# A change to a kernel

A Trainium2 kernel in raw Bass. Each change is traced through the code before it is run; then its result is given, and at the end why.

## The inputs

From the reference program:

~~~python
D_MODEL = 1024
BATCH = 1
SEQ = 256
DEPTH = 2
HEAD_DIM = 64
N_RET = 6
N_NSA = 6
N_KV = 2
HPG = N_NSA // N_KV
N_GM = 4
GM_DIM = 64
RET_W = N_RET * HEAD_DIM
NSA_W = N_NSA * HEAD_DIM
GM_W = N_GM * GM_DIM
MIX_W = RET_W + NSA_W + GM_W
RET_CHUNK = 128
CMP_LEN = 32
CMP_STRIDE = 16
SEL_BLOCK = 64
N_SEL = 16
WINDOW = 512
Q_BLOCK = 128
GM_CHUNK = 128
N_BUCKETS = 32
MAX_DISTANCE = 128
ROPE_THETA = 10000.0
D_FF = -(-8 * D_MODEL // (3 * 256)) * 256
SPLIT_SIZES = (RET_W, RET_W, RET_W, RET_W, NSA_W, 3 * 2 * N_KV * HEAD_DIM, 3 * N_NSA, 2 * GM_W)
IN_W = sum(SPLIT_SIZES)
EPS = 1e-6
BIG = 1e9
NEG = -1e30
N_EVEN = (DEPTH + 1) // 2
N_ODD = DEPTH // 2
HGRN_DIM = D_MODEL // 2
HGRN_HEAD_DIM = 128
HGRN_HEADS = HGRN_DIM // HGRN_HEAD_DIM
HGRN_CHUNK = 64
S5_DIM = D_MODEL - HGRN_DIM
S5_GROUP = 16
S5_GROUPS = S5_DIM // S5_GROUP
S5_STATE = 64
S5_DT_MIN = 1e-3
S5_DT_MAX = 1e-1
EVEN_IN = 4 * HGRN_DIM + S5_DIM
MLA_HEADS = 8
MLA_Q_RANK = 384
MLA_KV_RANK = 256
CONV_W = 3
def setup_inputs(seed=0):
    out = dict(first_inputs(seed))
    for name, value in second_inputs(seed + 1).items():
        if name != "x":
            out[name + "_2"] = value
    return out
def setup_inputs(seed=0):
    import zlib
    import numpy as np
    out = dict(_drawn_inputs(seed))
    spreads = {}
    factors = {'nsa_q_gain': 8.0,
     'nsa_k_gain': 8.0,
     'gm_b': 5.1,
     'norm_mix_g_2': 3.899,
     'norm_ffn_g_2': 3.883,
     'final_norm_g_2': 8.285,
     'hgrn_norm_g_2': 8.0,
     's5_a_re_2': 64.0,
     's5_a_im_2': 47.624,
     's5_log_dt_2': 50.2,
     's5_b_re_2': 64.0,
     's5_b_im_2': 64.0,
     's5_c_re_2': 64.0,
     's5_c_im_2': 64.0,
     's5_b_glu_2': 25.153,
     'mla_q_norm_g_2': 8.0,
     'mla_kv_norm_g_2': 8.0,
     'ffn_conv_b_2': 5.701}
    for name, (base, spread) in spreads.items():
        noise = np.random.default_rng([zlib.crc32(name.encode()), seed]).standard_normal(out[name].shape)
        drawn = base * np.exp(spread * noise) if base else spread * noise
        out[name] = __import__('jax').numpy.asarray(drawn.astype(out[name].dtype))
    for name, factor in factors.items():
        out[name] = (out[name] * factor).astype(out[name].dtype)
    return out
~~~

## The kernel

This version passes the check below. Parts that the changes do not touch are left out, as marked.

~~~python
from contextlib import ExitStack
import numpy as np
import concourse.bass as bass
from concourse import mybir
F32 = mybir.dt.float32
F32R = mybir.dt.float32r
I32 = mybir.dt.int32
ALU = mybir.AluOpType
ACT = mybir.ActivationFunctionType
AX_X = mybir.AxisListType.X
P = 128
T = 256
NT = T // P
D = 1024
KC = D // P
DEPTH = 2
HD = 64
NH = 6
HPG = 3
RET_W = NH * HD
IN_W = 3218
O_RQ, O_RK, O_RV, O_RG = 0, RET_W, 2 * RET_W, 3 * RET_W
O_NQ = 4 * RET_W
O_KV = O_NQ + RET_W
O_NG = O_KV + 768
O_GM = O_NG + 18
GM_W = 256
NCMP = 15
CMP_LEN, CMP_STRIDE = 32, 16
FF = 2816
FC = FF // P
FSTEP = 2
NSTEP = FC // FSTEP
LAG = 3
COLS = 512
EPS = 1e-6
NEG = -1e30
NBUCKET = 32
LINE = 512
HG = 4
HC = 64
NCH = T // HC
SD = 512
ST = 16
MH = 8
MQ, MKV, MR, MN, MV = 384, 256, 64, 128, 128
MQK = MN + MR
TWO_PI = 2.0 * np.pi
MAGIC = 12582912.0
CW1 = 6.28125
CW2 = float(np.float32(0.0019350051879882812))
CW3 = float(TWO_PI - CW1 - CW2)
PI_SAFE = 3.1415925
def shape_constants():
# ... lines 55 to 82 left out
    return {
        "const_ident": ident, "const_triu": triu, "const_tri64": tri64, "const_causal": causal,
        "const_rope": rope, "const_decay": decay, "const_onehot": onehot, "const_cmask": cmask,
        "const_gmask": gmask, "const_freq": np.tile(freq[None], (P, 1)),
    }
class Counts:
    def __init__(self):
        self.own, self.others = {}, {}
    def made(self, sem):
        self.own[sem.name] = self.own.get(sem.name, 0) + 1
        return self.own[sem.name]
    def next(self, sem, n=1):
        self.others[sem.name] = self.others.get(sem.name, 0) + n
        return self.others[sem.name]
class Banks:
    def __init__(self, tensor, full, free):
        self.t, self.full, self.free, self.at, self.n = tensor, full, free, {}, 0
    def turn(self):
        return self.free[self.n % len(self.free)], self.n // len(self.free)
    def fill(self, name):
        self.at[name] = self.n
        self.n += 1
        return self.bank(name)
    def bank(self, name):
        return self.t[:, self.at[name] % len(self.full), :]
    def fills(self, name):
        return self.full[self.at[name] % len(self.full)], 1
    def filled(self, name):
        return self.full[self.at[name] % len(self.full)], self.at[name] // len(self.full) + 1
    def frees(self, name):
        return self.free[self.at[name] % len(self.free)], 1
    def freed(self, name):
        return self.free[self.at[name] % len(self.free)], self.at[name] // len(self.free) + 1
class Weights:
    def __init__(self, raw, pairs, landed, low, manifest):
        self.raw, self.pairs, self.landed, self.low, self.manifest = raw, pairs, landed, low, manifest
        self.pieces = []
        self.split = []
        self.count = [0] * len(landed)
    def size(self, name):
        return self.manifest[name][0]
    def load(self, name):
        slot = len(self.pieces) % len(self.landed)
        self.count[slot] += 16 * len(self.manifest[name][1])
        self.pieces.append([name, slot, self.count[slot], None])
        return self.landed[slot], self.count[slot]
    def plain(self):
        name, slot = self.pieces[-1][:2]
        return self.raw[:, slot, 0:self.size(name)]
    def release(self, sem, value):
        self.pieces[-1][3] = (sem, value)
    def parts(self, name):
        self.load(name)
        self.split.append([len(self.pieces) - 1, None])
        self.release(self.low, len(self.split))
        return self.low, len(self.split)
    def pair(self, k=-1):
        k = k % len(self.split)
        n = self.size(self.pieces[self.split[k][0]][0])
        return [self.pairs[:, k % self.pairs.shape[1], h, 0:n] for h in range(2)]
    def used(self, sem, value):
        self.split[-1][1] = (sem, value)
    def source(self, k):
        name, slot = self.pieces[self.split[k][0]][:2]
        return self.raw[:, slot, 0:self.size(name)]
    def loaded(self, k):
        name, slot, value, _ = self.pieces[self.split[k][0]]
        return self.landed[slot], value
    def emptied(self, k):
        return self.split[k - self.pairs.shape[1]][1]
def build(nc, a, out):
    ctx = ExitStack()
    with ctx:
        def sb(name, shape, dt=F32):
            return ctx.enter_context(nc.sbuf_tensor(name, shape, dt))
        def sem(name):
            return ctx.enter_context(nc.semaphore(name))
        bias_line = nc.dram_tensor("bias_line", [NH, P, LINE], F32, kind="Internal")
        x = sb("x", [P, NT, D])
        rows = sb("rows", [P, NT, D])
        hTh = sb("hTh", [P, KC, T], F32R)
        hTl = sb("hTl", [P, KC, T], F32R)
        NRAW, NPAIR, PIECE = 3, 3, 2048
# ... lines 166 to 175 left out
        NVEC = 97
# ... lines 177 to 188 left out
        hidh = sb("hidh", [P, 4, T], F32R)
        hidl = sb("hidl", [P, 4, T], F32R)
        ARENA = 21888
        arena = sb("arena", [P, ARENA])
        class Carve:
            def __init__(self):
                self.at = 0
            def __call__(self, pattern=None, n=0, rows=P, **dims):
                v = arena[0:rows, self.at:self.at + n]
                self.at += n
                assert self.at <= ARENA, self.at
                return v.rearrange(pattern, **dims) if pattern else v
# ... lines 201 to 294 left out
        accum = ctx.enter_context(nc.psum_tensor("accum", [P, 4, COLS], F32))
        work = ctx.enter_context(nc.psum_tensor("work", [P, 4, COLS], F32))
        acc = Banks(accum, [sem(f"acc_full{i}") for i in range(4)], [sem(f"acc_free{i}") for i in range(4)])
        wk = Banks(work, [sem(f"work_full{i}") for i in range(4)], [sem(f"work_free{i}") for i in range(4)])
        man = {}
        def piece(name, w, n, pattern="p (c n) -> p c n", **dims):
            man[name] = (n, [(lambda s: s.rearrange(pattern, **dims), w)])
        def panel(name, w, k, cols):
            c0, c1_ = cols
            n, kc = c1_ - c0, k // P
            v = w[:, c0:c1_].rearrange("(c p) n -> p c n", p=P)
            per = min(kc, PIECE // n)
            for h in range(0, kc, per):
                piece((name, h // per), v[:, h:h + per, :], per * n, c=per)
        def ffn_panels(tag, w_in, w_out):
            wv = w_in.rearrange("(c p) n -> p c n", p=P)
            dv = w_out.rearrange("(c p) n -> p c n", p=P)
            for f in range(FC):
                man["gu", tag, f] = (PIECE, [
                    (lambda s, h=h: s.rearrange("p (c h n) -> p c h n", c=KC, h=2)[:, :, h, :],
                     wv[:, :, h * FF + f * P:h * FF + (f + 1) * P]) for h in range(2)])
            for j in range(NSTEP):
                piece(("dn", tag, j), dv[:, j * FSTEP:(j + 1) * FSTEP, :], PIECE, c=FSTEP)
        IN_COLS = [(c, min(c + COLS, IN_W)) for c in range(0, IN_W, COLS)]
        OUT_COLS = [(0, COLS), (COLS, D)]
# ... lines 320 to 337 left out
        ODD_COLS = [(0, 512), (512, 704)]
# ... lines 339 to 359 left out
        S = {n: sem(n) for n in names}
        W = Weights(wraw, wpair, [sem(f"raw_in{i}") for i in range(NRAW)], S["w_low"], man)
        VECTORS = []
        P1 = [(onehot, a["const_onehot"]), (relb[0:NBUCKET, :], a["rel_bias"])]
        TABLES = [(rope[:], a["const_rope"]),
                  (triu[:], a["const_triu"]), (tri64[:], a["const_tri64"]), (causal[:], a["const_causal"]), (cmask[:], a["const_cmask"]),
                  (gmask[:], a["const_gmask"]), (freq[:], a["const_freq"])]
        def vec(at, n, src, slot=0):
            (P1 if slot else VECTORS).append((vraw[at:at + n, slot, :], src))
# ... lines 369 to 400 left out
        def _(pe):
# ... lines 402 to 404 left out
            def turn_rows(n, src, blocks):
                for t in range(NT):
                    for q in range(blocks // 4):
                        pe.wait_ge(*wk.turn())
                        b = wk.fill(("T", n, t, q))
                        for k in range(4):
                            c = (4 * q + k) * P
                            i = tr(b[:, k * P:(k + 1) * P], src[:, t, c:c + P], ident[:])
                        i.then_inc(*wk.fills(("T", n, t, q)))
            def mm3(dst, still, move, start, stop):
                mm(dst, still[0], move[0], start=start, stop=False)
                mm(dst, still[0], move[1], start=False, stop=False)
                return mm(dst, still[1], move[0], start=False, stop=stop)
            def hT_at(c, tokens):
                return hTh[:, c, tokens], hTl[:, c, tokens]
            used = [0]
            def piece_used(i):
                i.then_inc(S["piece_used"], 1)
                used[0] += 1
                W.used(S["piece_used"], used[0])
            def rows_by(name, width):
                b = []
                for t in range(NT):
                    pe.wait_ge(*acc.turn())
                    b.append(acc.fill(name + (t,)))
                per = min(KC, PIECE // width)
                for u in range(KC // per):
                    pe.wait_ge(*W.parts((name, u)))
                    w = [m.rearrange("p (c n) -> p c n", c=per) for m in W.pair()]
                    for t in range(NT):
                        for k in range(per):
                            c = u * per + k
                            i = mm3(b[t][:, 0:width], hT_at(c, slice(t * P, (t + 1) * P)), [m[:, k, :] for m in w], c == 0, c == KC - 1)
                        if u == KC // per - 1:
                            i.then_inc(*acc.fills(name + (t,)))
                    if u < KC // per - 1:
                        piece_used(i)
                    else:
                        W.used(*acc.filled(name + (NT - 1,)))
            def hT_of(n):
                for t in range(NT):
                    pe.wait_ge(S["normed"], ln.next(S["normed"]))
                    for q in range(KC // 4):
                        pe.wait_ge(*wk.turn())
                        b = wk.fill(("T", n, t, q))
                        for k in range(4):
                            c = (4 * q + k) * P
                            i = mm(b[:, k * P:(k + 1) * P], x[:, t, c:c + P], diag[:, t, :], start=True, stop=True)
                        i.then_inc(*wk.fills(("T", n, t, q)))
                pe.wait_ge(S["hT_ready"], ln.next(S["hT_ready"], 4))
            def out_product(l):
                for g in range(2):
                    rows_by(("out", l, g), COLS)
            def ffn(n, tag):
                hT_of(n)
                y = []
                for q in range(4):
                    pe.wait_ge(*acc.turn())
                    y.append(acc.fill(("y", tag, q)))
                def gate_up(f):
                    pe.wait_ge(*wk.turn())
                    b = wk.fill(("gu", tag, f))
                    pe.wait_ge(*W.parts(("gu", tag, f)))
                    w = [m.rearrange("p (c h n) -> p c h n", c=KC, h=2) for m in W.pair()]
                    for h in range(2):
                        for c in range(KC):
                            i = mm3(b[:, h * T:(h + 1) * T], [m[:, c, h, :] for m in w], hT_at(c, slice(0, T)), c == 0, c == KC - 1)
                    i.then_inc(*wk.fills(("gu", tag, f)))
                    W.used(*wk.filled(("gu", tag, f)))
                def down(s):
                    pe.wait_ge(*W.parts(("dn", tag, s)))
                    w = [m.rearrange("p (c n) -> p c n", c=FSTEP) for m in W.pair()]
                    pe.wait_ge(S["hid_ready"], ln.next(S["hid_ready"], FSTEP))
                    for t in range(NT):
                        x_ = slice(t * P, (t + 1) * P)
                        for k in range(FSTEP):
                            f = FSTEP * s + k
                            for h in range(2):
                                i = mm3(y[2 * t + h], (hidh[:, f % 4, x_], hidl[:, f % 4, x_]), [m[:, k, h * COLS:(h + 1) * COLS] for m in w],
                                        f == 0, f == FC - 1)
                                if f == FC - 1:
                                    i.then_inc(*acc.fills(("y", tag, 2 * t + h)))
                    if s < NSTEP - 1:
                        i.then_inc(S["down_done"], 1)
                        W.used(S["down_done"], (NSTEP - 1) * tag + s + 1)
                    else:
                        W.used(*acc.filled(("y", tag, 3)))
                for s in range(NSTEP):
                    for f in range(FSTEP * s, FSTEP * s + FSTEP):
                        gate_up(f)
                    if s >= 1:
                        down(s - 1)
                down(NSTEP - 1)
            pe.wait_ge(S["ident_in"], 16)
            pe.wait_ge(S["vectors_in"], 16 * len(VECTORS))
            pe.wait_ge(*wk.turn())
            b = wk.fill(("vec", 0))
            tr(b[:, 0:NVEC], vraw[0:NVEC, 0, :], ident[0:NVEC, 0:NVEC]).then_inc(*wk.fills(("vec", 0)))
            def other_vectors():
                pe.wait_ge(S["params_in"], 16 * len(P1))
                pe.wait_ge(S["setup_ready"], ln.next(S["setup_ready"]))
                for k in (1, 2):
                    pe.wait_ge(*wk.turn())
                    b = wk.fill(("vec", k))
                    tr(b[:, 0:88], vraw[0:88, k, :], ident[0:88, 0:88]).then_inc(*wk.fills(("vec", k)))
                pe.wait_ge(*wk.turn())
                b = wk.fill(("pe",))
                tr(b[0:HD, 0:P], peraw, ident[:]).then_inc(*wk.fills(("pe",)))
                pe.wait_ge(*wk.turn())
                b = wk.fill(("line",))
                mm(b[0:NH, :], relb[:], onehot, start=True, stop=True).then_inc(*wk.fills(("line",)))
            for l in range(DEPTH):
                hT_of(("mix", l))
                if l == 0:
                    other_vectors()
                def in_panel(g):
                    rows_by(("in", l, g), IN_COLS[g][1] - IN_COLS[g][0])
                def ret_score(h):
                    pe.wait_ge(*wk.turn())
                    b = wk.fill(("rs", l, h))
                    r = slice(HD * (h % 2), HD * (h % 2) + HD)
                    mm(b[:, 0:T], kTr[r, h // 2, 0:P], qTr[r, h // 2, :], start=True, stop=True)
                    mm(b[:, T:T + P], kTr[r, h // 2, P:T], qTr[r, h // 2, P:T], start=True, stop=True).then_inc(*wk.fills(("rs", l, h)))
                for g in (3, 4, 5):
                    in_panel(g)
                pe.wait_ge(*acc.freed(("in", l, 4, NT - 1)))
                for j in range(2):
                    pe.wait_ge(*wk.turn())
                    b = wk.fill(("aT", l, j))
                    for g in range(2):
                        for t in range(NT):
# ... lines 536 to 628 left out
                for g in range(4):
                    i = mm(b[:, g * P:(g + 1) * P].rearrange("p (t n) -> p t n", t=NT), wsT[:, g, :],
                           vn[:, :, g * HD:(g + 1) * HD], start=True, stop=True)
                i.then_inc(*acc.fills(("gm", l)))
                steps = [(t, h) for t in range(NT) for h in range(NH)]
                banks = {}
                def score(n):
                    t, h = steps[n]
                    g, q = h // HPG, h % HPG
                    r = slice(HD * g, HD * g + HD)
                    K = P * (t + 1)
                    pe.wait_ge(*wk.turn())
                    b = wk.fill(("s", l, n))
                    for br in range(2):
                        i = mm(b[:, br * T:br * T + K], qTn[r, q, t * P:(t + 1) * P], kTn[r, br, 0:K], start=True, stop=True)
                    i.then_inc(*wk.fills(("s", l, n)))
                def turn_probs(n):
                    t, h = steps[n]
                    pe.wait_ge(S["probs_ready"], ln.next(S["probs_ready"]))
                    pe.wait_ge(*wk.turn())
                    b = wk.fill(("pT", l, n))
                    for br in range(2):
                        for k in range(t + 1):
                            c = (br * (t + 1) + k) * P
                            i = tr(b[:, c:c + P], probs[n % 4][:, br * T + k * P:br * T + (k + 1) * P], ident[:])
                    i.then_inc(*wk.fills(("pT", l, n)))
                def weigh(n):
                    t, h = steps[n]
                    if h == 0:
                        for br in range(3):
                            pe.wait_ge(*acc.turn())
                            banks[br] = acc.fill(("no", l, t, br))
                        if t == 0:
                            pe.wait_ge(*wk.freed(("pcT", l, 2)))
                    g = h // HPG
                    e = slice(h * HD, (h + 1) * HD)
                    i = mm(banks[0][:, e], pcT[0:NCMP, t * NH + h, :], kc[0:NCMP, P + g * HD:P + (g + 1) * HD], start=True, stop=True)
                    if h == NH - 1:
                        i.then_inc(*acc.fills(("no", l, t, 0)))
                    pe.wait_ge(*wk.freed(("pT", l, n)))
# ... lines 669 to 713 left out
            def even_panel(g):
# ... lines 715 to 717 left out
                for q in range(2):
                    pe.wait_ge(*acc.turn())
                    b = acc.fill(("even", g, q))
                    pe.wait_ge(*W.parts((("even", g), q)))
                    w = [m.rearrange("p (c n) -> p c n", c=KC) for m in W.pair()]
                    for k in range(2):
# ... lines 724 to 772 left out
            for q in range(5):
                if q < 4:
                    for k in range(4):
                        pe.wait_ge(*wk.turn())
                        j = wk.n % 4
                        b = wk.fill(("bu", q, j))
                        r = slice(32 * j, 32 * j + 32)
                        mm(b[:, 0:T], bbT[r, 0, q, :], uT[r, q, :], start=True, stop=True, tile_position=(32 * j, 0))
                        mm(b[:, T:2 * T], bbT[r, 1, q, :], uT[r, q, :], start=True, stop=True, tile_position=(32 * j, 0)).then_inc(*wk.fills(("bu", q, j)))
                if q == 2:
                    pe.wait_ge(S["mixed"], ln.next(S["mixed"]))
                    for t in range(NT):
                        pe.wait_ge(*wk.turn())
                        b = wk.fill(("eT", t))
                        for h in range(HG):
                            i = tr(b[:, h * P:(h + 1) * P], rows[:, t, h * P:(h + 1) * P], ident[:])
                        i.then_inc(*wk.fills(("eT", t)))
                if q:
                    cz, sz, cw, sw = turns[(q - 1) % 2]
                    pe.wait_ge(S["states_ready"], ln.next(S["states_ready"], 2 if q < 4 else 1))
                    if q == 4:
                        pe.wait_ge(S["last_turned"], 1)
                    pe.wait_ge(*acc.turn())
                    b = acc.fill(("sy", q - 1))
                    for j in range(4):
                        r = slice(32 * j, 32 * j + 32)
                        mm(b[r, 0:T], cT[:, 0, q - 1, r], cz[:, j, :], start=True, stop=False)
                        mm(b[r, 0:T], cT[:, 1, q - 1, r], sz[:, j, :], start=False, stop=False)
                        mm(b[r, 0:T], cT[:, 1, q - 1, r], cw[:, j, :], start=False, stop=False)
                        i = mm(b[r, 0:T], cT[:, 2, q - 1, r], sw[:, j, :], start=False, stop=True)
                    i.then_inc(*acc.fills(("sy", q - 1)))
            pe.wait_ge(*W.load(("glu", 0)))
            w = W.plain().rearrange("p (c n) -> p c n", c=4)
            b = []
            for o in range(4):
                pe.wait_ge(*wk.turn())
                b.append(wk.fill(("glu", o)))
            for c in range(4):
                pe.wait_ge(S["s5_z"], ln.next(S["s5_z"]))
                for o in range(4):
                    i = mm(b[o][:, 0:T], w[:, c, o * P:(o + 1) * P], zT[:, c, :], start=(c == 0), stop=(c == 3))
                    if c == 3:
# ... lines 815 to 877 left out
            pe.wait_ge(*wk.freed(("qrT", NT - 1)))
            for q in range(4):
                pe.wait_ge(*acc.freed(("qn", q)))
                pe.wait_ge(*acc.freed(("kn", q)))
                pe.wait_ge(*acc.freed(("v", q % 2, q // 2)))
            steps = [(t, h) for t in range(NT) for h in range(MH)]
            for n in range(len(steps) + LAG + 1):
                if n < len(steps):
                    t, h = steps[n]
                    K = P * (t + 1)
                    r = slice(HD * (h % 2), HD * (h % 2) + HD)
                    pe.wait_ge(*wk.turn())
                    b = wk.fill(("ms", n))
                    mm(b[:, 0:K], qnT[:, h, t * P:(t + 1) * P], knT[:, h, 0:K], start=True, stop=False)
                    mm(b[:, 0:K], qrT[r, h // 2, t * P:(t + 1) * P], krT[r, 0:K], start=False, stop=True).then_inc(*wk.fills(("ms", n)))
                if LAG <= n < len(steps) + LAG:
                    m = n - LAG
                    t, h = steps[m]
                    pe.wait_ge(S["m_norm"], ln.next(S["m_norm"]))
                    pe.wait_ge(*wk.turn())
                    b = wk.fill(("mpT", m))
                    for k in range(t + 1):
                        i = tr(b[:, k * P:(k + 1) * P], mp[:, m % 4, k * P:(k + 1) * P], ident[:])
                    i.then_inc(*wk.fills(("mpT", m)))
                if n > LAG:
                    m = n - LAG - 1
                    t, h = steps[m]
                    if h % 4 == 0:
                        pe.wait_ge(*acc.turn())
                        b2 = acc.fill(("mo", t, h // 4))
                    pe.wait_ge(*wk.freed(("mpT", m)))
                    for k in range(t + 1):
                        i = mm(b2[:, (h % 4) * P:(h % 4 + 1) * P], vt[:, k, h * MV:(h + 1) * MV], mpT[:, m % 4, k * P:(k + 1) * P],
                               start=(k == 0), stop=(k == t))
                    if h % 4 == 3:
                        i.then_inc(*acc.fills(("mo", t, h // 4)))
                    else:
                        i.then_inc(S["m_pv"], 1)
            for t in range(NT):
                for q in range(2):
# ... lines 918 to 921 left out
        def _(act):
            ln, own = Counts(), S["act_chain"]
            fn = nc.scalar.activation
            def norm(after):
                for t in range(NT):
                    act.wait_ge(*after(t))
                    fn(rows[:, t, :], x[:, t, :], ACT.Square, accum_out=ss[:, t:t + 1]).then_inc(S["norm_sums"], 1)
            highs = [0]
            def split_high(n):
                for k in range(highs[0], min(highs[0] + n, len(W.split))):
                    act.wait_ge(*W.loaded(k))
                    if k >= NPAIR:
                        act.wait_ge(*W.emptied(k))
                    fn(W.pair(k)[0], W.source(k), ACT.Copy).then_inc(S["w_high"], 1)
                    highs[0] = k + 1
            def hT_high(n, t, q):
                act.wait_ge(*wk.freed(("T", n, t, q)))
                fn(hTh[:, 4 * q:4 * q + 4, t * P:(t + 1) * P], stage[:, q, :].rearrange("p (k n) -> p k n", k=4), ACT.Copy).then_inc(S["hT_high"], 1)
            def normed_high(n):
                for t in range(NT):
                    for q in range(2):
                        hT_high(n, t, q)
                split_high(1)
            def mixed_high(l):
                for t in range(NT):
                    for q in range(2):
                        act.wait_ge(*wk.filled(("T", ("mixed", l), t, q)))
                        b = wk.bank(("T", ("mixed", l), t, q)).rearrange("p (k n) -> p k n", k=4)
                        fn(hTh[:, 4 * q:4 * q + 4, t * P:(t + 1) * P], b, ACT.Copy).then_inc(S["hT_high"], 1)
            def s5_steps(s):
                if s == 2:
# ... lines 953 to 965 left out
            def ffn(n, tag):
                normed_high(n)
                v = vecs[:, tag - 1, :] if tag >= 2 else None
                for s in range(NSTEP):
                    chunks = range(FSTEP * s, FSTEP * s + FSTEP)
                    if tag == DEPTH - 1:
                        s5_steps(s)
                    split_high(1)
                    for f in chunks:
                        act.wait_ge(*wk.filled(("gu", tag, f)))
                        b = wk.bank(("gu", tag, f))
                        if f >= 4:
                            act.wait_ge(S["hid_ready"], FC * tag + f - 3)
                        if tag < 2:
                            fn(sg[:, f % 4, :], b[:, 0:T], ACT.Silu).then_inc(S["act_silu"], 1)
                        else:
                            fn(sg[:, f % 4, :], b[:, 0:T], ACT.Identity, scale=v[:, 44 + f:45 + f], bias=v[:, 66 + f:67 + f]).then_inc(S["conv_in"], 1)
                    if tag >= 2:
                        for f in chunks:
                            act.wait_ge(S["conv_done"], ln.next(S["conv_done"]))
                            fn(sg[:, f % 4, :], sg[:, f % 4, :], ACT.Silu).then_inc(S["act_silu"], 1)
                    split_high(1)
                    for f in chunks:
                        act.wait_ge(*wk.freed(("gu", tag, f)))
                        if s >= 2:
                            act.wait_ge(S["down_done"], (NSTEP - 1) * tag + s - 1)
                        fn(hidh[:, f % 4, :], sg[:, f % 4, :], ACT.Copy).then_inc(S["hid_high"], 1)
                    if s:
                        split_high(1)
            act.dma_start(ident[:], a["const_ident"]).then_inc(S["ident_in"], 16)
            for dst, src in VECTORS:
                act.dma_start(dst, src, allow_slow_non_contiguous=True).then_inc(S["vectors_in"], 16)
            norm(lambda t: (S["x_in"], 16))
            for dst, src in P1:
                act.dma_start(dst, src, allow_slow_non_contiguous=True).then_inc(S["params_in"], 16)
            split_high(NPAIR - 1)
            def line_out():
                act.wait_ge(*wk.filled(("line",)))
                b = wk.bank(("line",))
                fn(line, b[0:NH, :], ACT.Copy).then_inc(*wk.frees(("line",)))
                act.wait_ge(*wk.freed(("line",)))
                act.dma_start(bias_line.ap(), line.unsqueeze(1).to_broadcast([NH, P, LINE])).then_inc(S["line_out"], 16)
                act.wait_ge(S["lb_arg"], ln.next(S["lb_arg"]))
                fn(lbt[:, 0:8], lbt[:, 0:8], ACT.Exp).then_inc(S["lb_exp"], 1)
            for l in range(DEPTH):
# ... lines 1011 to 1015 left out
                for n, g in enumerate((3, 4, 5, 0, 1, 2, 6)):
# ... lines 1017 to 1046 left out
                    if g == 2:
                        for t in range(NT):
                            for k, dst in enumerate((qTr, kTr)):
                                act.wait_ge(*wk.filled(("rT", l, t, k)))
                                b = wk.bank(("rT", l, t, k))
                                fn(dst[:, :, t * P:(t + 1) * P], b[:, 0:384].rearrange("p (b n) -> p b n", b=3), ACT.Copy).then_inc(*wk.frees(("rT", l, t, k)))
                split_high(1)
                act.wait_ge(*acc.freed(("in", l, 6, NT - 1)))
# ... lines 1055 to 1063 left out
                def exps(n):
                    t, h = n // NH, n % NH
                    K = P * (t + 1)
                    act.wait_ge(S["scores_ready"], ln.next(S["scores_ready"]))
                    for br in range(2):
                        s = probs[n % 4][:, br * T:br * T + K]
                        i = fn(s, s, ACT.Exp, bias=nmax[:, 2 * (n % 4) + br:2 * (n % 4) + br + 1], accum_out=lsum[:, t, h, 1 + br:2 + br])
                    i.then_inc(S["probs_ready"], 1)
                def probsT(n):
                    t = n // NH
                    w = 2 * (t + 1) * P
                    m = n - 3
                    if n >= 3 and m % NH < NH - 1:
                        act.wait_ge(S["pv_done"], (NH - 1) * (NT * l + m // NH) + m % NH + 1)
                    elif n >= 3:
                        act.wait_ge(*acc.filled(("no", l, m // NH, 2)))
                    act.wait_ge(*wk.filled(("pT", l, n)))
                    b = wk.bank(("pT", l, n))
                    fn(pT[:, n % 3, 0:w], b[:, 0:w], ACT.Copy).then_inc(*wk.frees(("pT", l, n)))
# ... lines 1083 to 1096 left out
                if l == DEPTH - 1:
                    act.wait_ge(S["mixed"], ln.next(S["mixed"], DEPTH))
                    for dst, src in P2:
                        act.dma_start(dst, src, allow_slow_non_contiguous=True).then_inc(S["s5_params_in"], 16)
                norm(lambda t: acc.freed(("out", l, 1, t)))
                ffn(("ffn", l), l)
            norm(lambda t: acc.freed(("y", 1, 2 * t + 1)))
            normed_high(("mix", 2))
            for n, g in enumerate((1, 0, 2, 3, 4)):
                split_high(1)
                for q in range(2):
# ... lines 1108 to 1111 left out
                    elif g in (0, 4):
                        dst = qTe if g == 0 else uT
                        fn(dst[:, 2 * q:2 * q + 2, :].rearrange("p h n -> p (h n)"), b, ACT.Copy).then_inc(*acc.frees(("even", g, q)))
                    else:
                        fn(eg[:, q, (g - 2) * 512:(g - 1) * 512], b, ACT.Copy).then_inc(*acc.frees(("even", g, q)))
# ... lines 1117 to 1135 left out
            for t in range(NT):
                act.wait_ge(*wk.freed(("eT", t)))
                fn(hTh[:, 0:4, t * P:(t + 1) * P], stage[:, t, :].rearrange("p (k n) -> p k n", k=4), ACT.Copy).then_inc(S["hT_high"], 1)
            for q in range(4):
                act.wait_ge(*acc.freed(("sy", q)))
                fn(zT[:, q, :], uT[:, q, :], ACT.Gelu_apprx_tanh).then_inc(S["s5_z"], 1)
            for o in range(4):
                act.wait_ge(*wk.filled(("glu", o)))
                fn(qTe[:, o, :], wk.bank(("glu", o))[:, 0:T], ACT.Tanh, scale=0.5, bias=small2[:, 8 + o:9 + o]).then_inc(*wk.frees(("glu", o)))
            for q in range(2):
                act.wait_ge(S["z_gated"], ln.next(S["z_gated"]))
                fn(hTh[:, 4 + 2 * q:6 + 2 * q, :], zT[:, 2 * q:2 * q + 2, :], ACT.Copy, scale=0.5).then_inc(S["hT_high"], 1)
            split_high(4)
            norm(lambda t: acc.freed(("out", 2, 1, t)))
# ... lines 1150 to 1185 left out
            for n in range(NT * MH + LAG):
                if n < NT * MH:
                    K = P * (n // MH + 1)
# ... lines 1189 to 1192 left out
                if n >= LAG:
                    m = n - LAG
                    K = P * (m // MH + 1)
# ... lines 1196 to 1205 left out
            for t in range(NT):
                for q in range(2):
                    act.wait_ge(*acc.filled(("mo", t, q)))
                    b = acc.bank(("mo", t, q)).rearrange("p (k n) -> p k n", k=4)
                    fn(hTh[:, 4 * q:4 * q + 4, t * P:(t + 1) * P], b, ACT.Copy).then_inc(S["hT_high"], 1)
            split_high(3)
            norm(lambda t: acc.freed(("out", 3, 1, t)))
# ... lines 1213 to 1215 left out
        def _(pool):
# ... lines 1217 to 1223 left out
            pool.wait_ge(S["setup_ready"], ln.made(S["setup_ready"]))
            def inverse_root(parts, c0, n, width, sem_):
                ts(rs[0:parts, c0:c0 + n], ss[0:parts, c0:c0 + n], 1.0 / width, EPS, ALU.mult, ALU.add).then_inc(own, 1)
                pool.wait_ge(own, ln.made(own))
                tt(rs[0:parts, c0:c0 + n], rs[0:parts, c0:c0 + n], mhalf[0:parts, 0:n], ALU.pow).then_inc(sem_, 1)
                pool.wait_ge(sem_, ln.made(sem_))
            def norm():
                for t in range(NT):
                    pool.wait_ge(S["norm_sums"], ln.next(S["norm_sums"]))
                    inverse_root(P, t, 1, D, S["norm_scale"])
            def heads(c0, n, width, parts=P):
                pool.wait_ge(S["head_sums"], ln.next(S["head_sums"]))
                inverse_root(parts, c0, n, width, S["head_scale"])
            def s5_tables():
                K = lambda k: prm[:, k, :]
# ... lines 1239 to 1297 left out
                def each(ap, n):
                    return ap.unsqueeze(2).to_broadcast([ap.shape[0], ST, n])
# ... lines 1300 to 1314 left out
                while n < T:
                    A, B = etmp[0][:, :, 0:n], etmp[1][:, :, 0:n]
# ... lines 1317 to 1350 left out
            for q in range(4):
                co, si = cosT[:, 4 * q:4 * q + 4, :], sinT[:, 4 * q:4 * q + 4, :]
                A, B, C, E_ = turns[q % 2]
# ... lines 1354 to 1369 left out
        def _(dve):
# ... lines 1371 to 1373 left out
            def over(ap, n):
                return ap.unsqueeze(len(ap.shape)).to_broadcast(list(ap.shape) + [n])
            def across(ap, at, n):
                s = list(ap.shape)
                return ap.unsqueeze(at).to_broadcast(s[:at] + [n] + s[at:])
            lows = [0]
            def split_low(n):
                for k in range(lows[0], min(lows[0] + n, len(W.split))):
                    dve.wait_ge(S["w_high"], k + 1)
                    hi, lo = W.pair(k)
                    tt(lo, W.source(k), hi, ALU.subtract).then_inc(S["w_low"], 1)
                    lows[0] = k + 1
            def into_hT(n, gain):
                def low(t, q):
                    c = (slice(None), slice(4 * q, 4 * q + 4), slice(t * P, (t + 1) * P))
                    dve.wait_ge(S["hT_high"], ln.next(S["hT_high"]))
                    tt(hTl[c], stage[:, q, :].rearrange("p (k n) -> p k n", k=4), hTh[c], ALU.subtract).then_inc(S["hT_ready"], 1)
                for t in range(NT):
                    dve.wait_ge(S["norm_scale"], ln.next(S["norm_scale"]))
                    ts(diag[:, t, :], ident[:], rs[:, t:t + 1], None, ALU.mult).then_inc(S["normed"], 1)
                for t in range(NT):
                    for q in range(2):
# ... lines 1396 to 1405 left out
            def mixed_low(l):
                for t in range(NT):
                    for q in range(2):
                        c = (slice(None), slice(4 * q, 4 * q + 4), slice(t * P, (t + 1) * P))
                        b = wk.bank(("T", ("mixed", l), t, q)).rearrange("p (k n) -> p k n", k=4)
                        dve.wait_ge(S["hT_high"], ln.next(S["hT_high"]))
                        tt(hTl[c], b, hTh[c], ALU.subtract).then_inc(*wk.frees(("T", ("mixed", l), t, q)))
            def add_out(tag):
                for t in range(NT):
                    for g in range(2):
                        name = "y", tag, 2 * t + g
                        dve.wait_ge(*acc.filled(name))
                        xs = x[:, t, g * COLS:(g + 1) * COLS]
                        tt(xs, xs, acc.bank(name), ALU.add).then_inc(*acc.frees(name))
            def add_mix(l, g):
                for t in range(NT):
                    dve.wait_ge(*acc.filled(("out", l, g, t)))
                    xs = x[:, t, g * COLS:(g + 1) * COLS]
                    tt(xs, xs, acc.bank(("out", l, g, t)), ALU.add).then_inc(*acc.frees(("out", l, g, t)))
            def ffn(n, tag, gain):
                into_hT(n, gain)
                w = vecs[:, tag - 1, :] if tag >= 2 else None
                for s in range(NSTEP):
                    chunks = range(FSTEP * s, FSTEP * s + FSTEP)
                    split_low(1)
                    if tag >= 2:
                        for f in chunks:
                            c, b = sg[:, f % 4, :], wk.bank(("gu", tag, f))
                            dve.wait_ge(S["conv_in"], ln.next(S["conv_in"]))
                            stt(c[:, 1:T], b[:, 0:T - 1], w[:, 22 + f:23 + f], c[:, 1:T], ALU.mult, ALU.add).then_inc(own, 1)
                            dve.wait_ge(own, ln.made(own))
                            stt(c[:, 2:T], b[:, 0:T - 2], w[:, f:f + 1], c[:, 2:T], ALU.mult, ALU.add).then_inc(S["conv_done"], 1)
                    for f in chunks:
                        b = wk.bank(("gu", tag, f))
                        dve.wait_ge(S["act_silu"], ln.next(S["act_silu"]))
                        tt(sg[:, f % 4, :], sg[:, f % 4, :], b[:, T:2 * T], ALU.mult).then_inc(*wk.frees(("gu", tag, f)))
                    split_low(1)
                    for f in chunks:
                        dve.wait_ge(S["hid_high"], ln.next(S["hid_high"]))
                        tt(hidl[:, f % 4, :], sg[:, f % 4, :], hidh[:, f % 4, :], ALU.subtract).then_inc(S["hid_ready"], 1)
                    if s:
                        split_low(1)
                add_out(tag)
            def rotate(src, cos, sin, heads, tmp):
                lo, hi = src[:, :, :, 0:32], src[:, :, :, 32:64]
                c, s = across(cos, 2, heads), across(sin, 2, heads)
                tmp = [tmp[k].rearrange("p (t h d) -> p t h d", t=NT, h=heads) for k in range(4)]
                for k, (p_, q_) in enumerate(((lo, c), (hi, s), (hi, c), (lo, s))):
                    tt(tmp[k], p_, q_, ALU.mult).then_inc(own, 1)
                    dve.wait_ge(own, ln.made(own))
                tt(lo, tmp[0], tmp[1], ALU.subtract).then_inc(own, 1)
                dve.wait_ge(own, ln.made(own))
                tt(hi, tmp[2], tmp[3], ALU.add).then_inc(own, 1)
                dve.wait_ge(own, ln.made(own))
            def combine(l, t):
                dve.wait_ge(S["probs_ready"], NT * NH * l + NH * (t + 1))
                v.reciprocal(lsum[:, t], lsum[:, t]).then_inc(own, 1)
                dve.wait_ge(own, ln.made(own))
# ... lines 1464 to 1466 left out
                for br in range(3):
# ... lines 1468 to 1472 left out
                    if br:
                        to = S["mixed"] if t and br == 2 else own
                        tt(dst, dst, o, ALU.add).then_inc(to, 1)
                        dve.wait_ge(to, ln.made(to))
            dve.wait_ge(S["ident_in"], 16)
# ... lines 1478 to 1480 left out
            def other_vectors():
                for k in (1, 2):
                    dve.wait_ge(*wk.filled(("vec", k)))
                    v.tensor_copy(vecs[:, k, 0:88], wk.bank(("vec", k))[:, 0:88]).then_inc(*wk.frees(("vec", k)))
                dve.wait_ge(*wk.filled(("pe",)))
                b = wk.bank(("pe",))
                v.tensor_copy(peT[:].rearrange("p j k -> p (j k)"), b[0:HD, 0:P]).then_inc(*wk.frees(("pe",)))
                dve.wait_ge(*wk.freed(("pe",)))
                l0, l1 = vecs[:, 0, V_LB:V_LB + 4], vecs[:, 0, V_LB + 4:V_LB + 8]
                tt(lbt[:, 8:12], l0, l1, ALU.max).then_inc(own, 1)
                dve.wait_ge(own, ln.made(own))
                tt(lbt[:, 0:4], l0, lbt[:, 8:12], ALU.subtract).then_inc(own, 1)
                dve.wait_ge(own, ln.made(own))
                tt(lbt[:, 4:8], l1, lbt[:, 8:12], ALU.subtract).then_inc(S["lb_arg"], 1)
                dve.wait_ge(S["lb_arg"], ln.made(S["lb_arg"]))
                dve.wait_ge(S["lb_exp"], ln.next(S["lb_exp"]))
                tt(lbt[:, 12:16], lbt[:, 0:4], lbt[:, 4:8], ALU.add).then_inc(own, 1)
                dve.wait_ge(own, ln.made(own))
                v.reciprocal(lbt[:, 12:16], lbt[:, 12:16]).then_inc(own, 1)
                dve.wait_ge(own, ln.made(own))
                tt(lbt[:, 8:12], lbt[:, 0:4], lbt[:, 12:16], ALU.mult).then_inc(own, 1)
                dve.wait_ge(own, ln.made(own))
                ts(lbt[:, 12:16], lbt[:, 8:12], -0.5, 0.5, ALU.mult, ALU.add).then_inc(own, 1)
                dve.wait_ge(own, ln.made(own))
                tt(lbt[:, 8:12], lbt[:, 8:12], lbt[:, 12:16], ALU.add).then_inc(own, 1)
                dve.wait_ge(own, ln.made(own))
            split_low(1)
            for l in range(DEPTH):
# ... lines 1509 to 1556 left out
                def decay_scores(heads_):
                    for h in heads_:
                        dve.wait_ge(*wk.filled(("rs", l, h)))
                        b = wk.bank(("rs", l, h))
                        if h >= 4:
                            dve.wait_ge(S["ret_mixed"], (NH - 1) * l + h - 3)
                        tt(sT[:, h % 4, 0:T], b[:, 0:T], decay[:, h, :], ALU.mult)
                        tt(sT[:, h % 4, T:T + P], b[:, T:T + P], decay[:, h, 0:P], ALU.mult).then_inc(*wk.frees(("rs", l, h)))
# ... lines 1565 to 1635 left out
                for n in range(NT * NH):
                    t, h = n // NH, n % NH
                    K = P * (t + 1)
# ... lines 1639 to 1644 left out
                    dve.wait_ge(*wk.freed(("s", l, n)))
                    v.tensor_reduce(nmax[:, 2 * (n % 4):2 * (n % 4) + 2], s, AX_X, ALU.max, negate=True).then_inc(S["scores_ready"], 1)
                    if n == 1:
                        dve.wait_ge(*acc.filled(("gm", l)))
# ... lines 1649 to 1682 left out
            for r in range(2):
                for key_, dst in (("bbT", bbT), ("cT", cT)):
                    dve.wait_ge(*wk.filled((key_, r)))
                    b = wk.bank((key_, r))
                    if key_ == "cT" and r == 0:
                        ts(cT[:, 2].rearrange("p i n -> p (i n)"), b, -1.0, None, ALU.mult).then_inc(own, 1)
                        dve.wait_ge(own, ln.made(own))
                    v.tensor_copy(dst[:, r].rearrange("p i n -> p (i n)"), b).then_inc(*wk.frees((key_, r)))
                    dve.wait_ge(*wk.freed((key_, r)))
            into_hT(("mix", 2), V_MIX2)
# ... lines 1693 to 1771 left out
            def s5_rows(q):
                dve.wait_ge(*acc.filled(("sy", q)))
                b = acc.bank(("sy", q))
                stt(uT[:, q, :], uT[:, q, :], vecs[:, 0, V_SD + q:V_SD + q + 1], b[:, 0:T], ALU.mult, ALU.add).then_inc(*acc.frees(("sy", q)))
            for q in range(4):
                co, si = cosT[:, 4 * q:4 * q + 4, :], sinT[:, 4 * q:4 * q + 4, :]
                A, B, C, E_ = turns[q % 2]
# ... lines 1779 to 1806 left out
                if q == 3:
                    for t in range(NT):
                        c = (slice(None), slice(0, 4), slice(t * P, (t + 1) * P))
                        dve.wait_ge(S["hT_high"], ln.next(S["hT_high"]))
                        tt(hTl[c], stage[:, t, :].rearrange("p (k n) -> p k n", k=4), hTh[c], ALU.subtract).then_inc(S["hT_ready"], 1)
                        dve.wait_ge(S["hT_ready"], ln.made(S["hT_ready"]))
            dve.wait_ge(S["scanned"], 8)
# ... lines 1814 to 1823 left out
            for q in range(2):
                h, c = slice(2 * q, 2 * q + 2), slice(4 + 2 * q, 6 + 2 * q)
                dve.wait_ge(S["hT_high"], ln.next(S["hT_high"]))
                stt(hTl[:, c, :], zT[:, h], 0.5, hTh[:, c, :], ALU.mult, ALU.subtract).then_inc(S["hT_ready"], 1)
                dve.wait_ge(S["hT_ready"], ln.made(S["hT_ready"]))
            split_low(3)
# ... lines 1830 to 1887 left out
            for n in range(NT * MH + 1):
                if n < NT * MH:
                    K = P * (n // MH + 1)
# ... lines 1891 to 1896 left out
                    dve.wait_ge(*wk.freed(("ms", n)))
                    v.tensor_reduce(mst[:, n:n + 1], s_, AX_X, ALU.max, negate=True).then_inc(S["m_scores"], 1)
                if n >= 1:
                    m = n - 1
                    K = P * (m // MH + 1)
                    dve.wait_ge(S["m_probs"], ln.next(S["m_probs"]))
                    v.reciprocal(mst[:, 32 + m:33 + m], mst[:, 16 + m:17 + m]).then_inc(own, 1)
                    dve.wait_ge(own, ln.made(own))
                    ts(mp[:, m % 4, 0:K], mp[:, m % 4, 0:K], mst[:, 32 + m:33 + m], None, ALU.mult).then_inc(S["m_norm"], 1)
                if n in (6, 8, 10):
                    split_low(1)
            for t in range(NT):
                for q in range(2):
                    c = (slice(None), slice(4 * q, 4 * q + 4), slice(t * P, (t + 1) * P))
                    b = acc.bank(("mo", t, q)).rearrange("p (k n) -> p k n", k=4)
                    dve.wait_ge(S["hT_high"], ln.next(S["hT_high"]))
                    tt(hTl[c], b, hTh[c], ALU.subtract).then_inc(*acc.frees(("mo", t, q)))
            split_low(2)
            add_mix(3, 0)
# ... lines 1916 to 1923 left out
        def _(sp):
            xv = a["x"].rearrange("b (t p) d -> p (b t) d", p=P)
            sp.dma_start(x[:], xv).then_inc(S["x_in"], 16)
            for k, (name, slot, _, _) in enumerate(W.pieces):
                if k == NRAW:
                    for dst, src in TABLES:
                        sp.dma_start(dst, src, allow_slow_non_contiguous=True).then_inc(S["tables_in"], 16)
                if k >= NRAW:
                    sp.wait_ge(*W.pieces[k - NRAW][3])
# ... lines 1933 to 1940 left out
_INS = """x attn_norm w_in w_out nsa_q_gain nsa_k_gain cmp_pe cmp_w1 cmp_w2 gm_ws gm_b ffn_norm w_gate_up w_down rel_bias
# ... lines 1942 to 1944 left out
def kernel(**inputs):
# ... lines 1946 to 1949 left out
    for name in _INS:
        v = np.ascontiguousarray(inputs[name])
        arrays["in_" + name] = v
        aps[name] = nc.dram_tensor("in_" + name, v.shape, mybir.dt.from_np(v.dtype), kind="ExternalInput").ap()
    for name, v in shape_constants().items():
        v = np.ascontiguousarray(v)
        arrays[name] = v
        aps[name] = nc.dram_tensor(name, v.shape, F32, kind="ExternalInput").ap()
    out = nc.dram_tensor("out", (1, T, D), F32, kind="ExternalOutput").ap()
# ... lines 1959 to 1962 left out
~~~

## The check

Each version is built for the chip and then run in the instruction-level simulator with its race detector on. The run must end, and the outputs must be finite and agree with the reference within bounds. A version can fail by a data race, a semaphore race, a deadlock, NaN or inf, wrong values, a read of memory that it has not written, or a refusal by the build. The simulator fills memory that was never written with NaN and refuses most reads of bytes that still belong to an earlier tile. The race detector takes semaphore waits and drains, with what follows from them, as order. Queue order serves between TensorE's matmuls and transposes, except in the row-tile case below; on another engine it does not order a compute instruction's write after an earlier compute instruction's read, whatever the distance. It also counts as data races, when nothing orders them, two engines on one PSUM bank and 32-partition quadrant, reads included; two matmuls from different row tiles of one tiling mode into one bank and quadrant; and two Pool instructions in which different Q7 cores both read or both write the same 16 partitions, the cores being counted from each operand's start partition. A wait on an engine's compute instruction covers its earlier compute instructions. Most reads of SBUF or PSUM bytes last written under another tensor's name are refused, padding included.

## Change 1, to the kernel above

~~~diff
--- before.py
+++ after.py
@@ -31,6 +31,7 @@
 FC = FF // P
 FSTEP = 2
 NSTEP = FC // FSTEP
+NORM_IDLE, SPLIT_IDLE, STEP_IDLE, MLA_IDLE, S5_IDLE = 14, 10, 0, 0, 0
 LAG = 3
 COLS = 512
 EPS = 1e-6
@@ -441,22 +442,31 @@
                         piece_used(i)
                     else:
                         W.used(*acc.filled(name + (NT - 1,)))
-            def hT_of(n):
-                for t in range(NT):
-                    pe.wait_ge(S["normed"], ln.next(S["normed"]))
+            def keep_warm(dst, parts, n):
+                for _ in range(n):
+                    mm(dst[:, 0:2 * T].rearrange("p (c n) -> p c n", c=2), parts[:, 0, 0:P], parts[:, 0:2, :], start=True, stop=True)
+            def hT_of(n, idle=True):
+                for t in range(NT):
                     for q in range(KC // 4):
                         pe.wait_ge(*wk.turn())
                         b = wk.fill(("T", n, t, q))
+                        if q == 0:
+                            if idle and t == 0:
+                                keep_warm(b, hidh, NORM_IDLE)
+                            pe.wait_ge(S["normed"], ln.next(S["normed"]))
                         for k in range(4):
                             c = (4 * q + k) * P
                             i = mm(b[:, k * P:(k + 1) * P], x[:, t, c:c + P], diag[:, t, :], start=True, stop=True)
                         i.then_inc(*wk.fills(("T", n, t, q)))
+                if idle:
+                    pe.wait_ge(*acc.turn())
+                    keep_warm(acc.t[:, acc.n % 4, :], hidh, SPLIT_IDLE)
                 pe.wait_ge(S["hT_ready"], ln.next(S["hT_ready"], 4))
             def out_product(l):
                 for g in range(2):
                     rows_by(("out", l, g), COLS)
             def ffn(n, tag):
-                hT_of(n)
+                hT_of(n, idle=tag > 0)
                 y = []
                 for q in range(4):
                     pe.wait_ge(*acc.turn())
@@ -514,7 +524,7 @@
                 b = wk.fill(("line",))
                 mm(b[0:NH, :], relb[:], onehot, start=True, stop=True).then_inc(*wk.fills(("line",)))
             for l in range(DEPTH):
-                hT_of(("mix", l))
+                hT_of(("mix", l), idle=l > 0)
                 if l == 0:
                     other_vectors()
                 def in_panel(g):
@@ -644,9 +654,10 @@
                     i.then_inc(*wk.fills(("s", l, n)))
                 def turn_probs(n):
                     t, h = steps[n]
-                    pe.wait_ge(S["probs_ready"], ln.next(S["probs_ready"]))
                     pe.wait_ge(*wk.turn())
                     b = wk.fill(("pT", l, n))
+                    keep_warm(b, hTh, STEP_IDLE)
+                    pe.wait_ge(S["probs_ready"], ln.next(S["probs_ready"]))
                     for br in range(2):
                         for k in range(t + 1):
                             c = (br * (t + 1) + k) * P
@@ -789,11 +800,12 @@
                         i.then_inc(*wk.fills(("eT", t)))
                 if q:
                     cz, sz, cw, sw = turns[(q - 1) % 2]
+                    pe.wait_ge(*acc.turn())
+                    b = acc.fill(("sy", q - 1))
+                    keep_warm(b, hidh, S5_IDLE)
                     pe.wait_ge(S["states_ready"], ln.next(S["states_ready"], 2 if q < 4 else 1))
                     if q == 4:
                         pe.wait_ge(S["last_turned"], 1)
-                    pe.wait_ge(*acc.turn())
-                    b = acc.fill(("sy", q - 1))
                     for j in range(4):
                         r = slice(32 * j, 32 * j + 32)
                         mm(b[r, 0:T], cT[:, 0, q - 1, r], cz[:, j, :], start=True, stop=False)
@@ -893,9 +905,10 @@
                 if LAG <= n < len(steps) + LAG:
                     m = n - LAG
                     t, h = steps[m]
-                    pe.wait_ge(S["m_norm"], ln.next(S["m_norm"]))
                     pe.wait_ge(*wk.turn())
                     b = wk.fill(("mpT", m))
+                    keep_warm(b, hTh, MLA_IDLE)
+                    pe.wait_ge(S["m_norm"], ln.next(S["m_norm"]))
                     for k in range(t + 1):
                         i = tr(b[:, k * P:(k + 1) * P], mp[:, m % 4, k * P:(k + 1) * P], ident[:])
                     i.then_inc(*wk.fills(("mpT", m)))
~~~

### Trace

1. Hunks in order.
- Constants: NORM_IDLE 14, SPLIT_IDLE 10, the other three 0.
- `keep_warm`: n matmuls into a bank's 512 columns, reading `parts[:, 0, 0:P]` and `parts[:, 0:2, :]`.
- `hT_of`: the `normed` wait moves behind the first `wk.turn()` and `wk.fill`; 14 dummies go into that `work` bank at t=0; 10 more go into `accum` bank `acc.n % 4`, behind a new `acc.turn()` wait.
- `ffn`: idle only for tag > 0.
- Mix loop: idle only for l > 0.
- `turn_probs`: the `probs_ready` wait moves behind turn and fill, with 0 dummies.
- S5 outputs: `acc.turn()` and fill move ahead of `states_ready` and `last_turned`, with 0 dummies.
- MLA: `m_norm` moves behind turn and fill, with 0 dummies.

2. Shapes of the dummy. `dst[:, 0:2 * T]` is 512 fp32 columns, which is the whole bank (`COLS` = 512), viewed [128, 2, 256]. The moving operand `hidh[:, 0:2, :]` is [128, 2, 256], 512 columns. The stationary operand is [128, 128]. Contraction is over all 128 partitions. The Trainium skill's PSUM page limits one matmul to one 2 KiB bank, and 512 fp32 fills exactly one. `hidh` is F32R in SBUF, the type already used as matmul operand by `down`. The gm product already passes a rearranged three-dimensional output with a three-dimensional moving operand to `mm`. The body of `mm` lies in left-out lines 402 to 404. Nothing in the printed shapes is illegal.

3. Is `hidh` written before its first dummy read? The first `hT_of` is ("mix", 0), idle False. The second is ffn tag 0, where `idle=tag > 0` is False. During ffn 0, ACT runs `fn(hidh[:, f % 4, :], sg[:, f % 4, :], ACT.Copy)` for f = 0..21, so slots 0..3 are all written over 256 columns. The first dummy read is at ("mix", 1), after it. The name is `hidh` on both sides, a tensor of its own and not an arena carve.

4. Is that read ordered after the last writes? In ffn 0 each `down(s)` waits `hid_ready` with a step of 2; s = 0 waits 2, s = 5 waits 12, s = 10 waits 22. DVE increments it after waiting `hid_high`, which ACT raises on the copy to `hidh`. At 22 every copy of tag 0 is complete. PE issues the ("mix", 1) dummies after that wait. Tags 1, 2 and 3 give 44, 66 and 88 in the same manner, so the later dummies are covered too.

5. Can ACT overwrite `hidh` while dummies read it? The next printed writer is the following ffn, s = 0. Before f = 0 it waits `wk.freed(("gu", tag, f))`. DVE increments that after `act_silu`, which ACT raised after `wk.filled(("gu", tag, f))`, itself raised on a PE matmul issued after `hT_of`. A wait on an engine's compute instruction covers its earlier compute instructions, so the dummies have finished reading. Slots 0 and 1 are the only ones read. No other printed line of the even or odd mixer writes `hidh`; left-out lines cannot be checked.

6. The `work` bank. For t=0, q=0 with wk.n = N, PE waits `work_free[N % 4] >= N // 4`, then fills, then issues 14 full-bank writes, then waits `normed`, then four products of 128 columns. The old user of the bank, N−4, was released by its final reader. For gu, ACT reads first, and DVE frees after waiting `act_silu`; the ("mixed", l) banks are freed by `mixed_low` after `hT_high`. No reader remains on that bank and quadrant. The new reader waits `wk.filled(("T", n, t, q))`, whose increment is attached to the last real product.

7. Could the dummy values survive into hT? Each of the four products has start=True and overwrites its 128 columns, together 0..511. The per-bank clearing of written bits is harmless, since none of the four accumulates. The dummies are issued earlier on the same queue and all use the full array, so queue order serves between them.

8. The `accum` bank. The dummies use `acc.n % 4` without a fill, behind `acc.turn()`. For ffn 1, the last four fills are ("out", 1, 0, 0), (0, 1), (1, 0), (1, 1), two per `rows_by`. The next bank is that of ("out", 1, 0, 0), freed by `add_mix` on DVE. Writing after that increment is ordered against its only reader. For ("mix", 1) the last four are ("y", 0, 0..3), freed by `add_out`. ("mix", 2) follows y of tag 1, and ffn 2 and ffn 3 follow the out banks of 2 and 3. The odd mix call itself is not printed, but an `acc.turn()` wait keeps the same discipline there.

9. Does leaving `acc.n` alone upset the next user? `rows_by` waits the same turn and value again, already met, and fills the same bank. Its c == 0 product starts with start=True over `0:width`, and its reader is released only by its own `acc.fills`. For ffn, `y` starts with f == 0 likewise, covering 512 columns in each of four banks. Dummies add no increments, so every count stays.

10. Can the new `acc.turn()` deadlock? It comes after the T products, before `hT_ready`. The frees it needs come from `add_out` or `add_mix`. ACT's `norm` waits on `acc.freed` of the last banks before it yields `norm_sums`, and Pool's `norm_scale` and DVE's `normed` follow. PE passed `normed`, so DVE had already performed these adds. The wait is met by then.

11. Can the moved waits deadlock or mispair? In `hT_of` both the turn and `normed` waits stood before the first real product; now only dummies lie between them, and no other engine waits on a dummy. `ln.next(S["normed"])` is still called once per t, in order. In `turn_probs`, S5 and MLA no instruction is issued between the reordered waits because `range(0)` is empty. The same conditions must hold jointly before the same next instruction. For S5 q = 1..4, `acc.fill(("sy", q - 1))` keeps its place among acc fills; the eT and bu fills go to wk. Nothing changes there.

12. Row tiles. S5 products with `tile_position` and half-array scores go to banks separated from the dummies by a released turn. After the dummies on the accum bank, the next users `rows_by`, `even_panel` and `y` contract all 128 partitions. No pair of different row tiles of one mode meets there.

13. Weighing. No printed line gives a fault. The dummies cost finite products of finite hidden values and are discarded. The riskiest new access is the read of `hidh` at ("mix", 1), closed by `pe.wait_ge(S["hid_ready"], ln.next(S["hid_ready"], FSTEP))` before it and by ACT's wait on `wk.freed(("gu", tag, f))` after it. The remaining doubt is an unprinted use of `hidh` in the mixers. The forecast is that the version passes.

Verdict before the run: it passes the check (chance of passing: 90 in 100).

### Result

The version passed the check.

## Why change 1 passed

A near version read memory that it had not written, or went out of bounds:

~~~text
RuntimeError: Attempt to read data for sbuf tensor hidh (id: 30) accessed memory that's uninitialized
~~~

From that version to this one:

~~~diff
--- before.py
+++ after.py
@@ -32,5 +32,5 @@
 FSTEP = 2
 NSTEP = FC // FSTEP
-NORM_IDLE, SPLIT_IDLE, STEP_IDLE, MLA_IDLE, S5_IDLE = 14, 10, 4, 4, 12
+NORM_IDLE, SPLIT_IDLE, STEP_IDLE, MLA_IDLE, S5_IDLE = 14, 10, 0, 0, 0
 LAG = 3
 COLS = 512
@@ -467,5 +467,5 @@
                     rows_by(("out", l, g), COLS)
             def ffn(n, tag):
-                hT_of(n)
+                hT_of(n, idle=tag > 0)
                 y = []
                 for q in range(4):
~~~

The version holds because the discarded matmuls read `hidh` only after it has been written. The checker's rule is that a plain matmul's read of memory never written is refused, even where the result is thrown away.

The first writer is ACT's `fn(hidh[:, f % 4, :], sg[:, f % 4, :], ACT.Copy)` inside ffn tag 0. Its `hT_of` runs before that loop, and `idle=tag > 0` gives False there. `idle=l > 0` does the same for ("mix", 0). The first dummy read therefore falls in ("mix", 1), after `down` has waited for `hid_ready` up to 22, which covers all 22 copies.

The near version called `hT_of(n)` in ffn, with `idle=True` by default, so `keep_warm(b, hidh, NORM_IDLE)` read `hidh` at tag 0 with nothing written. That matches "sbuf tensor hidh (id: 30) accessed memory that's uninitialized". The message does not name the instruction; this one is likely, since the S5 dummies on `hidh` come only after two ffns, and the step and MLA dummies read `hTh`.

The banks are safe as well. The `work` dummies stand behind `wk.turn()` and the `accum` dummies behind `acc.turn()`. The real products that follow start with `start=True` and overwrite.

The trace in hindsight. The forecast was right. Step 3 decided it: with `idle=tag > 0` False at tag 0, ACT's copies fill all four slots of `hidh` before ("mix", 1) reads two of them. Step 4 adds the order: 11 waits of 2 reach 22, then 44, 66 and 88 for the later tags.

Steps 2, 5 and 8 leaned on left-out lines: the body of `mm`, possible writers of `hidh` in the mixers, and the odd mix call. The pass settles for the checker that the operands build and that no unseen line spoils those accesses. Behaviour on a chip was not run.

To carry over. When filler matmuls are added to a shared helper, list every call of the helper in program order and check that the tensor they read has been written before the first call that enables them; a discarded result does not excuse the read in the checker.
